# A change to a kernel

A Trainium2 kernel in Tile. Each change is traced through the code before it is run; then its result is given, and at the end why.

## The inputs

From the reference program:

~~~python
D_MODEL = 2048
BATCH = 1
SEQ = 512
DEPTH = 1
CHUNK = 64
N_MIXERS = 2
EPS = 1e-6
SSM_EXPAND = 2
D_INNER = SSM_EXPAND * D_MODEL
SSM_HEADDIM = 64
SSM_HEADS = D_INNER // SSM_HEADDIM
SSM_GROUPS = 8
SSM_HEADS_PER_GROUP = SSM_HEADS // SSM_GROUPS
SSM_STATE = 128
SSM_CONV = 4
SSD_CHUNK = CHUNK
CONV_DIM = D_INNER + 2 * SSM_GROUPS * SSM_STATE
SSM_IN = D_INNER + CONV_DIM + SSM_HEADS
DT_MIN = 1e-3
DT_MAX = 1e-1
POOL_EXPAND = 2
D_POOL = POOL_EXPAND * D_MODEL
POOL_WINDOWS = (2, 4, 8, 16)
POOL_GROUPS = len(POOL_WINDOWS)
POOL_GROUP_DIM = D_POOL // POOL_GROUPS
kernel_name = "hybrid_ssd_multiscale_pool_trunk"
_drawn_inputs = setup_inputs
def setup_inputs(seed: int = 0) -> dict:
    key = jax.random.key(seed)
    ks = jax.random.split(key, 20)
    n_a = (DEPTH + N_MIXERS - 1) // N_MIXERS
    n_b = DEPTH // N_MIXERS
    f32 = jnp.float32
    x = jax.random.normal(ks[0], (BATCH, SEQ, D_MODEL), f32)
    ln_g = 1.0 + 0.05 * jax.random.normal(ks[1], (DEPTH, D_MODEL), f32)
    final_g = 1.0 + 0.05 * jax.random.normal(ks[2], (D_MODEL,), f32)
    ssm_w_in = jax.random.normal(ks[3], (n_a, D_MODEL, SSM_IN), f32) * D_MODEL ** -0.5
    ssm_conv_w = jax.random.normal(ks[4], (n_a, SSM_CONV, CONV_DIM), f32) * SSM_CONV ** -0.5
    ssm_conv_b = 0.01 * jax.random.normal(ks[5], (n_a, CONV_DIM), f32)
    u_dt = jax.random.uniform(ks[6], (n_a, SSM_HEADS), f32)
    dt0 = jnp.exp(u_dt * (np.log(DT_MAX) - np.log(DT_MIN)) + np.log(DT_MIN))
    ssm_dt_bias = dt0 + jnp.log(-jnp.expm1(-dt0))
    ssm_a_log = jnp.log(jax.random.uniform(ks[7], (n_a, SSM_HEADS), f32, 1.0, 16.0))
    ssm_d = 1.0 + 0.1 * jax.random.normal(ks[8], (n_a, SSM_HEADS), f32)
    ssm_norm_g = 1.0 + 0.05 * jax.random.normal(ks[9], (n_a, D_INNER), f32)
    ssm_w_out = jax.random.normal(ks[10], (n_a, D_INNER, D_MODEL), f32) * D_INNER ** -0.5
    pool_w_in = jax.random.normal(ks[11], (n_b, D_MODEL, 2 * D_POOL), f32) * D_MODEL ** -0.5
    pool_w_group = jax.random.normal(ks[12], (n_b, POOL_GROUPS, POOL_GROUP_DIM, POOL_GROUP_DIM), f32) * POOL_GROUP_DIM ** -0.5
    pool_scale = 1.0 + 0.1 * jax.random.normal(ks[13], (n_b, D_POOL), f32)
    pool_w_out = jax.random.normal(ks[14], (n_b, D_POOL, D_MODEL), f32) * D_POOL ** -0.5
    return {"x": x, "ln_g": ln_g, "final_g": final_g,
            "ssm_w_in": ssm_w_in, "ssm_conv_w": ssm_conv_w, "ssm_conv_b": ssm_conv_b,
            "ssm_dt_bias": ssm_dt_bias, "ssm_a_log": ssm_a_log, "ssm_d": ssm_d,
            "ssm_norm_g": ssm_norm_g, "ssm_w_out": ssm_w_out,
            "pool_w_in": pool_w_in, "pool_w_group": pool_w_group,
            "pool_scale": pool_scale, "pool_w_out": pool_w_out}
def setup_inputs(seed=0):
    import zlib
    import numpy as np
    out = dict(_drawn_inputs(seed))
    spreads = {}
    factors = {'ssm_conv_b': 5.767}
    for name, (base, spread) in spreads.items():
        noise = np.random.default_rng([zlib.crc32(name.encode()), seed]).standard_normal(out[name].shape)
        drawn = base * np.exp(spread * noise) if base else spread * noise
        out[name] = __import__('jax').numpy.asarray(drawn.astype(out[name].dtype))
    for name, factor in factors.items():
        out[name] = (out[name] * factor).astype(out[name].dtype)
    return out
~~~

## The kernel

This version passes the check below.

~~~python
from contextlib import ExitStack
import numpy as np
import concourse.bass as bass
import concourse.tile as tile
from concourse import mybir
from concourse._compat import with_exitstack
from concourse.masks import make_identity
F32 = mybir.dt.float32
F32R = mybir.dt.float32r
AF = mybir.ActivationFunctionType
ALU = mybir.AluOpType
MANUAL = {mybir.EngineType.PE, mybir.EngineType.SP}
P = 128
L = 512
DM = 2048
KT = DM // P
DI = 4096
G = 8
H = 64
HD = 64
NC = L // P
UPG = 4
NU = G * UPG
EPS = 1e-6
@with_exitstack
def mamba_layer(ctx: ExitStack, tc: tile.TileContext, d: dict, out: bass.AP):
    nc = tc.nc
    V, S, T, Q = nc.vector, nc.scalar, nc.tensor, nc.gpsimd
    sl = slice(None)
    ctx.enter_context(tc.manual_schedule(engines=MANUAL))
    const = ctx.enter_context(tc.tile_pool(name="const", bufs=1))
    wp = ctx.enter_context(tc.tile_pool(name="wp", bufs=3))
    yp0 = ctx.enter_context(tc.tile_pool(name="yp0", bufs=2))
    dram = ctx.enter_context(tc.tile_pool(name="dram", bufs=1, space=bass.MemoryType.DRAM))
    def psum(name, bufs):
        return tc.tile_pool(name=name, bufs=bufs, space=bass.MemoryType.PSUM)
    ps_mm = ctx.enter_context(psum("ps_mm", 2))
    ph1 = ExitStack()
    sp = ph1.enter_context(tc.tile_pool(name="ssd", bufs=1))
    phx = ExitStack()
    xp = phx.enter_context(tc.tile_pool(name="xhat", bufs=1, side="right"))
    ps_tr = ph1.enter_context(psum("ps_tr", 2))
    ps_yd = ph1.enter_context(psum("ps_yd", 1))
    ps_yo = ph1.enter_context(psum("ps_yo", 1))
    ps_st = ph1.enter_context(psum("ps_st", 1))
    lng = const.tile([P, KT], F32, name="lng")
    S.dma_start(lng, d["lng"])
    one = const.tile([P, 1], F32, name="one")
    V.memset(one, 1.0)
    S.activation(one, one, AF.Identity)
    par = const.tile([P, 48 * 5 + 2 * NU], F32, name="par")
    convw = par[:, 0:192].rearrange("p (t k) -> p t k", k=4)
    convb = par[:, 192:240]
    dskip = par[:, 240:240 + NU]
    ng = par[:, 240 + NU:240 + 2 * NU]
    dab = const.tile([P, 2 * H], F32, name="dab")
    dtb, expa = dab[:, 0:H], dab[:, H:2 * H]
    def load_piece(src, shape, parts=1):
        raw = wp.tile(shape, F32, name="raw", bufs=2)
        n = shape[1] // parts
        for i in range(parts):
            nc.sync.dma_start(raw[:, i * n:(i + 1) * n, :], src[:, i * n:(i + 1) * n, :])
        return raw
    def split_piece(raw, shape, parts=1):
        hi = wp.tile(shape, F32R, name="hi")
        lo = wp.tile(shape, F32R, name="lo")
        n = shape[1] // parts
        for i in range(parts):
            c = slice(i * n, (i + 1) * n)
            S.copy(out=hi[:, c, :], in_=raw[:, c, :])
            V.tensor_tensor(out=lo[:, c, :], in0=raw[:, c, :], in1=hi[:, c, :], op=ALU.subtract)
        return hi, lo
    def rsqrt_small(dst, ssq, pool, n, width, tag, bufs=1):
        v = pool.tile([P, width], F32, name=f"{tag}_v", bufs=bufs)
        V.tensor_scalar(out=v, in0=ssq, scalar1=1.0 / n, scalar2=EPS, op0=ALU.mult, op1=ALU.add)
        r = pool.tile([P, width], F32, name=f"{tag}_r", bufs=bufs)
        S.activation(r, v, AF.Sqrt)
        V.reciprocal(r, r)
        t = pool.tile([P, width], F32, name=f"{tag}_t", bufs=bufs)
        V.tensor_tensor(out=t, in0=r, in1=r, op=ALU.mult)
        V.tensor_tensor(out=t, in0=t, in1=v, op=ALU.mult)
        V.tensor_scalar(out=t, in0=t, scalar1=-0.5, scalar2=1.5, op0=ALU.mult, op1=ALU.add)
        V.tensor_tensor(out=dst, in0=r, in1=t, op=ALU.mult)
    yscr = [dram.tile([P, UPG, L], F32, name=f"yscr{g}") for g in range(G)]
    cscr = dram.tile([H, L], F32, name="cscr")
    escr = dram.tile([H, 2 * P], F32, name="escr")
    seq = [("B", 0), ("C", 0)]
    for u in range(NU):
        if u % UPG == UPG - 1 and u + 1 < NU:
            seq += [("B", (u + 1) // UPG), ("C", (u + 1) // UPG)]
        seq += [("x", u), ("z", u)]
    tile_of = {"z": 0, "x": 32, "B": 64, "C": 72}
    at = {s: i for i, s in enumerate(seq)}
    WSH = [P, 8, P]
    OSH = [P, 2, L]
    NP = 2 * len(seq)
    pieces = {}
    def w_src(n):
        kind, i = seq[n // 2]
        return d["wi"][tile_of[kind] + i, :, (n % 2) * 8:(n % 2) * 8 + 8, :]
    def get_piece(n):
        if n in pieces:
            return
        if n < NP:
            pieces[n] = split_piece(load_piece(w_src(n), WSH), WSH)
        else:
            kb, s, k2 = (n - NP) // 8, (n - NP) // 2 % 4, n % 2
            if kb < G - 1:
                pieces[n] = split_piece(load_piece(d["wo"][kb, s, :, 2 * k2:2 * k2 + 2, :], OSH), OSH)
    xh = [xp.tile([P, L], F32R, name=f"xh{k}") for k in range(KT)]
    xl = [xp.tile([P, L], F32R, name=f"xl{k}") for k in range(KT)]
    xr2 = [sp.tile([P, L + 3], F32, name=f"xr{i}") for i in range(2)]
    xbuf = [("csb", 2, 0), ("csb", 2, 0), ("m", 1, 0), ("msh", 1, 0), ("msl", 1, 0)]
    def load_x(k2):
        name, bufs, _ = xbuf[k2 % 5]
        raw = sp.tile([P, 2, L], F32, name=name, bufs=bufs)
        n = 2 if k2 else 1
        for j in range(0, 2, n):
            nc.sync.dma_start(raw[:, j:j + n, :], d["xT"][:, 2 * k2 + j:2 * k2 + j + n, :])
        return raw
    def split_x(k2, raw):
        for j in range(2):
            k = 2 * k2 + j
            S.activation(xh[k], raw[:, j, :], AF.Identity, scale=lng[:, k:k + 1])
            V.scalar_tensor_tensor(out=xl[k], in0=raw[:, j, :], scalar=lng[:, k:k + 1],
                                   in1=xh[k].bitcast(F32), op0=ALU.mult, op1=ALU.subtract)
    sx = const.tile([P, L], F32, name="sx")
    def square_x(k2, raw):
        S.activation(raw, raw, AF.Square)
        for j in range(2):
            if k2 + j == 0:
                V.tensor_copy(out=sx, in_=raw[:, 0, :])
            else:
                V.tensor_tensor(out=sx, in0=sx, in1=raw[:, j, :], op=ALU.add)
    def mm_k(ps, w, k8, k):
        hi, lo = w
        T.matmul(ps, hi[:, k8, :], xh[k], start=k == 0, stop=False)
        T.matmul(ps, hi[:, k8, :], xl[k], start=False, stop=False)
        T.matmul(ps, lo[:, k8, :], xh[k], start=False, stop=k == KT - 1)
    ps_bc = ps_yd.tile([P, 2, L], F32, name="yd")
    w0, raws, xraw = {}, {}, {}
    def bc_raw(t, half):
        raws[t, half] = wp.tile(WSH, F32, name="raw", bufs=2)
        w0[t, half] = (wp.tile(WSH, F32R, name="hi"), wp.tile(WSH, F32R, name="lo"))
    def bc_load(t, half, c):
        nc.sync.dma_start(raws[t, half][:, c, :], w_src(2 * t + half)[:, c, :])
    def bc_split(t, half, c):
        raw, (hi, lo) = raws[t, half], w0[t, half]
        S.copy(out=hi[:, c, :], in_=raw[:, c, :])
        V.tensor_tensor(out=lo[:, c, :], in0=raw[:, c, :], in1=hi[:, c, :], op=ALU.subtract)
    q0, q1 = slice(0, 4), slice(4, 8)
    for t in range(2):
        bc_raw(t, 0)
    bc_load(0, 0, q0)
    xraw[0] = load_x(0)
    bc_load(1, 0, q0)
    xraw[1] = load_x(1)
    bc_load(0, 0, q1)
    bc_load(1, 0, q1)
    xraw[2] = load_x(2)
    for k in range(KT):
        if k == 0:
            bc_split(0, 0, q0)
            split_x(0, xraw[0])
            bc_split(1, 0, q0)
        elif k % 2 == 0:
            split_x(k // 2, xraw[k // 2])
        if k % 2 == 0:
            square_x(k // 2, xraw.pop(k // 2))
        if k == 2:
            for t in range(2):
                bc_split(t, 0, q1)
            xraw[3] = load_x(3)
        if k == 4:
            for t in range(2):
                bc_raw(t, 1)
                bc_load(t, 1, sl)
                if t == 0:
                    xraw[4] = load_x(4)
            xraw[5] = load_x(5)
        if k == 6:
            for t in range(2):
                bc_split(t, 1, q0)
            xraw[6] = load_x(6)
            xraw[7] = load_x(7)
        if k == 8:
            for t in range(2):
                bc_split(t, 1, q1)
        if k == 10:
            nc.sync.dma_start(par, d["par"])
            get_piece(4)
            nc.sync.dma_start(dab, d["dab"].partition_broadcast(P))
        if k == 12:
            get_piece(5)
        for t in range(2):
            mm_k(ps_bc[:, t, :], w0[t, k // 8], k % 8, k)
    ident = const.tile([P, P], F32, name="ident")
    make_identity(nc, ident)
    mask = const.tile([P, 3, P], F32, name="mask")
    Q.memset(mask, 1.0)
    for i in (0, 2):
        Q.affine_select(out=mask[:, i, :], in_=mask[:, i, :], compare_op=ALU.is_ge, fill=0.0, base=0,
                        pattern=[[1, P]], channel_multiplier=-1)
    tri = mask[:, 0, :]
    ones = const.tile([P, P], F32, name="ones")
    Q.memset(ones, 1.0)
    for x in xr2:
        Q.memset(x[:, 0:3], 0.0)
    rtok = const.tile([P, NC], F32, name="rtok")
    rbc = const.tile([P, L], F32, name="rbc")
    def x_norm():
        pssq = ps_tr.tile([P, L], F32, name="tr")
        for c in range(NC):
            T.matmul(pssq[:, c:c + 1], sx[:, c * P:(c + 1) * P], ones[:, 0:1], start=True, stop=True)
        rsqrt_small(rtok, pssq[:, 0:NC], const, DM, NC, "rx")
        diag = sp.tile([P, NC, P], F32, name="xs", bufs=2)
        for c in range(NC):
            V.tensor_scalar(out=diag[:, c, :], in0=ident, scalar1=rtok[:, c:c + 1], scalar2=None, op0=ALU.mult)
        def rest():
            prb = ps_tr.tile([P, L], F32, name="tr")
            for c in range(NC):
                T.matmul(prb[:, c * P:(c + 1) * P], ones, diag[:, c, :], start=True, stop=True)
            V.tensor_copy(out=rbc, in_=prb)
        return rest
    dt = const.tile([P, NC, H], F32, name="dt")
    cs = const.tile([P, NC, H], F32, name="cs")
    wl = const.tile([P, NC, H], F32, name="wl")
    win = const.tile([P, 2, H], F32, name="win")
    dts = {}
    def dt_load():
        wd = load_piece(d["wdt"], [P, KT, HD])
        wa = [sp.tile([P, KT // 2, P], F32R, name=n) for n in ("msh", "msl")]
        for i in range(2):
            c = slice(i * 8, i * 8 + 8)
            S.copy(out=wa[i][:, :, 0:H], in_=wd[:, c, :])
            V.tensor_tensor(out=wa[i][:, :, H:P], in0=wd[:, c, :], in1=wa[i][:, :, 0:H], op=ALU.subtract)
        dts["w"] = wa
    def dt_mm():
        ps = ps_tr.tile([P, L], F32, name="tr")
        for k in range(KT):
            w = dts["w"][k // 8][:, k % 8, :]
            T.matmul(ps, w, xh[k], start=k == 0, stop=False)
            T.matmul(ps, w, xl[k], start=False, stop=k == KT - 1)
        dr = sp.tile([P, L], F32, name="xs", bufs=2)
        V.tensor_tensor(out=dr, in0=ps, in1=rbc, op=ALU.mult)
        dts["r"] = dr
    def dt_softplus():
        pt = ps_tr.tile([P, NC, P], F32, name="tr")
        for c in range(NC):
            T.transpose(pt[:, c, :], dts["r"][:, c * P:(c + 1) * P], ident)
        t0 = sp.tile([P, NC, H], F32, name="z", bufs=2)
        t1 = sp.tile([P, NC, H], F32, name="y", bufs=2)
        t2 = sp.tile([P, NC, H], F32, name="z", bufs=2)
        V.tensor_tensor(out=t0, in0=pt[:, :, 0:H], in1=dtb.unsqueeze(1).to_broadcast([P, NC, H]), op=ALU.add)
        V.tensor_tensor(out=t0, in0=pt[:, :, H:P], in1=t0, op=ALU.add)
        V.scalar_tensor_tensor(out=t1, in0=t0, scalar=-1.0, in1=t0, op0=ALU.mult, op1=ALU.max)
        S.activation(t1, t1, AF.Exp, scale=-1.0)
        V.tensor_scalar(out=t2, in0=t1, scalar1=2.0, scalar2=None, op0=ALU.add)
        V.reciprocal(t2, t2)
        V.tensor_tensor(out=t1, in0=t1, in1=t2, op=ALU.mult)
        V.tensor_tensor(out=t2, in0=t1, in1=t1, op=ALU.mult)
        q = sp.tile([P, NC, H], F32, name="y", bufs=2)
        V.tensor_scalar(out=q, in0=t2, scalar1=1.0 / 17, scalar2=None, op0=ALU.mult)
        for n in (15, 13, 11, 9, 7, 5, 3):
            V.scalar_tensor_tensor(out=q, in0=q, scalar=1.0 / n, in1=t2, op0=ALU.add, op1=ALU.mult)
        V.scalar_tensor_tensor(out=q, in0=q, scalar=1.0, in1=t1, op0=ALU.add, op1=ALU.mult)
        V.tensor_scalar(out=t0, in0=t0, scalar1=0.0, scalar2=None, op0=ALU.max)
        V.scalar_tensor_tensor(out=dt, in0=q, scalar=2.0, in1=t0, op0=ALU.mult, op1=ALU.add)
        S.activation(expa, expa, AF.Exp)
        V.scalar_tensor_tensor(out=t1, in0=dt, scalar=-1.0, in1=expa.unsqueeze(1).to_broadcast([P, NC, H]),
                               op0=ALU.mult, op1=ALU.mult)
        dts["a"] = t1
    def dt_sums():
        pc = ps_tr.tile([P, NC, H], F32, name="tr")
        T.matmul(pc, tri, dts["a"], start=True, stop=True)
        V.tensor_copy(out=cs, in_=pc)
        pl = ps_tr.tile([P, NC, H], F32, name="tr")
        T.matmul(pl, ones, dts["a"], start=True, stop=True)
        V.tensor_tensor(out=wl, in0=pl, in1=cs, op=ALU.subtract)
        V.tensor_tensor(out=win[:, 0, :], in0=pl[:, 1, :], in1=wl[:, 0, :], op=ALU.add)
        V.tensor_copy(out=win[:, 1, :], in_=wl[:, 1, :])
        S.activation(win, win, AF.Exp)
    def dt_spread():
        pct = ps_tr.tile([H, NC, P], F32, name="tr")
        for c in range(NC):
            T.transpose(pct[:, c, :], cs[:, c, :], ident)
        cst = sp.tile([H, NC, P], F32, name="z", bufs=2)
        V.tensor_copy(out=cst, in_=pct)
        nc.sync.dma_start(cscr, cst.rearrange("h c l -> h (c l)"))
        ec = sp.tile([H, 2, P], F32, name="y", bufs=2)
        S.activation(ec[:, 0, :], cst[:, 2, :], AF.Exp)
        S.activation(ec[:, 1, :], cst[:, 3, :], AF.Exp, bias=cst[:, 2, P - 1:P])
        nc.sync.dma_start(escr, ec.rearrange("h c l -> h (c l)"))
    nconv = [0]
    def conv_silu(ps, t, name, bufs):
        xr = xr2[nconv[0] % 2]
        nconv[0] += 1
        V.tensor_tensor(out=xr[:, 3:L + 3], in0=ps, in1=rbc, op=ALU.mult)
        ca = sp.tile([P, L], F32, name=name, bufs=bufs)
        V.tensor_scalar(out=ca, in0=xr[:, 3:L + 3], scalar1=convw[:, t, 3:4], scalar2=convb[:, t:t + 1],
                        op0=ALU.mult, op1=ALU.add)
        for k in range(3):
            V.scalar_tensor_tensor(out=ca, in0=xr[:, k:k + L], scalar=convw[:, t, k:k + 1], in1=ca,
                                   op0=ALU.mult, op1=ALU.add)
        S.activation(ca, ca, AF.Silu)
        return ca
    def split(src, shape, name, bufs=1):
        hi = sp.tile(shape, F32R, name=name + "h", bufs=bufs)
        lo = sp.tile(shape, F32R, name=name + "l", bufs=bufs)
        S.copy(out=hi, in_=src)
        V.tensor_tensor(out=lo, in0=src, in1=hi, op=ALU.subtract)
        return hi, lo
    def mm3(o, a, b, sa, sb):
        T.matmul(o, a[0][sa], b[0][sb], start=True, stop=False)
        T.matmul(o, a[0][sa], b[1][sb], start=False, stop=False)
        T.matmul(o, a[1][sa], b[0][sb], start=False, stop=True)
    gr = [dict() for _ in range(G)]
    un = [dict() for _ in range(NU)]
    def g_b(g, ps):
        gr[g]["Bs"] = conv_silu(ps, 32 + g, "bc", 2)
        gr[g]["B"] = split(gr[g]["Bs"], [P, L], "bs")
    def g_bt(g):
        pbt = ps_tr.tile([P, 2, P], F32, name="tr")
        for c in range(2):
            T.transpose(pbt[:, c, :], gr[g]["Bs"][:, c * P:(c + 1) * P], ident)
        gr[g]["Bt"] = split(pbt, [P, 2, P], "bt", 2)
    def g_c(g, ps):
        gr[g]["C"] = split(conv_silu(ps, 40 + g, "bc", 2), [P, L], "cst", 2)
    def g_cb(g):
        cbm = sp.tile([P, 2, 3, P], F32, name="cbm")
        for i in range(2):
            pcb = ps_tr.tile([P, 3, P], F32, name="tr")
            s0 = slice(i * 2 * P, i * 2 * P + P)
            s1 = slice(i * 2 * P + P, (i + 1) * 2 * P)
            l2 = slice(i * 2 * P, (i + 1) * 2 * P)
            mm3(pcb[:, 0:2, :], gr[g]["B"], gr[g]["C"], (sl, s0), (sl, l2))
            mm3(pcb[:, 2, :], gr[g]["B"], gr[g]["C"], (sl, s1), (sl, s1))
            V.tensor_tensor(out=cbm[:, i], in0=pcb, in1=mask, op=ALU.mult)
        gr[g]["cbm"] = cbm
    def u_load(u):
        csb = sp.tile([P, 2, L], F32, name="csb", bufs=2)
        nc.sync.dma_start(csb, cscr[2 * u:2 * u + 2, :].partition_broadcast(P))
        ecs = sp.tile([P, 2 * P], F32, name="ecs", bufs=3)
        for hh in range(2):
            nc.sync.dma_start(ecs[hh * HD:hh * HD + HD, :], escr[2 * u + hh, :].partition_broadcast(HD))
        un[u]["csb"], un[u]["ecs"] = csb, ecs
    def u_decay(u):
        csb, h0, cbm = un[u]["csb"], 2 * u, gr[u // UPG]["cbm"]
        m = sp.tile([P, 2, 6 * P], F32, name="m")
        ma = m[:, :, 0:4 * P].rearrange("p c (h l) -> p c h l", h=2)
        mb = m[:, :, 4 * P:6 * P].rearrange("p c (h l) -> p c h l", h=2)
        for i in range(2):
            for hh in range(2):
                h = h0 + hh
                la = csb[:, hh, i * 2 * P:i * 2 * P + P]
                lb = csb[:, hh, i * 2 * P + P:(i + 1) * 2 * P]
                V.tensor_scalar(out=ma[:, i, hh, 0:P], in0=la, scalar1=cs[:, 2 * i, h:h + 1], scalar2=0.0,
                                op0=ALU.subtract, op1=ALU.min)
                V.tensor_scalar(out=ma[:, i, hh, P:2 * P], in0=lb, scalar1=wl[:, 2 * i, h:h + 1], scalar2=0.0,
                                op0=ALU.add, op1=ALU.min)
                V.tensor_scalar(out=mb[:, i, hh, :], in0=lb, scalar1=cs[:, 2 * i + 1, h:h + 1], scalar2=0.0,
                                op0=ALU.subtract, op1=ALU.min)
        S.activation(m, m, AF.Exp)
        for i in range(2):
            V.tensor_tensor(out=ma[:, i], in0=ma[:, i], op=ALU.mult,
                            in1=cbm[:, i, 0:2, :].rearrange("p b l -> p (b l)").unsqueeze(1).to_broadcast([P, 2, 2 * P]))
            V.tensor_tensor(out=mb[:, i], in0=mb[:, i], op=ALU.mult,
                            in1=cbm[:, i, 2, :].unsqueeze(1).to_broadcast([P, 2, P]))
        un[u]["ms"] = split(m, [P, 2, 6 * P], "ms")
    def u_x(u, ps):
        un[u]["xs"] = conv_silu(ps, u, "xs", 2)
    def u_xt(u):
        xs, h0 = un[u]["xs"], 2 * u
        pt = ps_tr.tile([P, NC, 2, HD], F32, name="tr")
        for c in range(NC):
            T.transpose(pt[:, c], xs[:, c * P:(c + 1) * P], ident)
        xd = sp.tile([P, NC, 2, HD], F32, name="xd")
        V.tensor_tensor(out=xd, in0=pt, in1=dt[:, :, h0:h0 + 2].unsqueeze(3).to_broadcast([P, NC, 2, HD]),
                        op=ALU.mult)
        xw = sp.tile([P, 2, 2, HD], F32, name="xw")
        V.tensor_tensor(out=xw, in0=xd[:, 0:2],
                        in1=win[:, :, h0:h0 + 2].unsqueeze(3).to_broadcast([P, 2, 2, HD]), op=ALU.mult)
        un[u]["xws"] = split(xw, [P, 2, 2, HD], "xws")
        un[u]["xdt"] = split(xd, [P, NC, 2, HD], "xdt")
    def u_state(u):
        pst = ps_st.tile([P, 2 * HD], F32, name="st")
        Bt, xw = gr[u // UPG]["Bt"], un[u]["xws"]
        terms = [(Bt[0], xw[0]), (Bt[0], xw[1]), (Bt[1], xw[0])]
        for c in range(2):
            for i, (a, b) in enumerate(terms):
                T.matmul(pst, a[:, c, :], b[:, c].rearrange("p h d -> p (h d)"), start=c + i == 0, stop=c + i == 3)
        un[u]["sts"] = split(pst, [P, 2 * HD], "sts")
    def u_yd(u, i):
        if i == 0:
            un[u]["pyd"] = ps_yd.tile([P, 2, 2, 2 * P], F32, name="yd")
        pyd, xs = un[u]["pyd"], un[u]["xs"]
        x, m = un[u]["xdt"], un[u]["ms"]
        terms = [(x[0], m[0]), (x[0], m[1]), (x[1], m[0])]
        for j, (a, b) in enumerate(terms):
            T.matmul(pyd[:, i].rearrange("p h l -> p (h l)"), a[:, 2 * i].rearrange("p h d -> p (h d)"),
                     b[:, i, 0:4 * P], start=j == 0, stop=False)
        for j, (a, b) in enumerate(terms):
            T.matmul(pyd[:, i, :, P:2 * P], a[:, 2 * i + 1].rearrange("p h d -> p (h d)"),
                     b[:, i, 4 * P:6 * P].rearrange("p (h l) -> p h l", h=2), start=False, stop=j == 2)
        if i == 1:
            y = sp.tile([P, L], F32, name="y", bufs=2)
            for hh in range(2):
                r = slice(hh * HD, hh * HD + HD)
                V.scalar_tensor_tensor(out=y[r].rearrange("p (c l) -> p c l", c=2),
                                       in0=xs[r].rearrange("p (c l) -> p c l", c=2),
                                       scalar=dskip[r, u:u + 1], in1=pyd[r, :, hh, :],
                                       op0=ALU.mult, op1=ALU.add)
            un[u]["y"] = y
    def u_z(u, ps):
        z = sp.tile([P, L], F32, name="z", bufs=2)
        V.tensor_tensor(out=z, in0=ps, in1=rbc, op=ALU.mult)
        S.activation(z, z, AF.Silu)
        un[u]["z"] = z
    def u_yo(u):
        y, ecs = un[u]["y"], un[u]["ecs"]
        pyo = ps_yo.tile([P, 2 * P], F32, name="yo")
        mm3(pyo, un[u]["sts"], gr[u // UPG]["C"], (sl,), (sl, slice(2 * P, L)))
        V.tensor_tensor(out=ecs, in0=pyo, in1=ecs, op=ALU.mult)
        V.tensor_tensor(out=y[:, 2 * P:L], in0=y[:, 2 * P:L], in1=ecs, op=ALU.add)
        V.tensor_tensor(out=y, in0=y, in1=un[u]["z"], op=ALU.mult)
        nc.sync.dma_start(yscr[u // UPG][:, u % UPG, :], y)
        sq = sp.tile([P, L], F32, name="z", bufs=2)
        if u == 0:
            S.activation(sx, y, AF.Square)
        else:
            S.activation(sq, y, AF.Square)
            V.tensor_tensor(out=sx, in0=sx, in1=sq, op=ALU.add)
    ev = {}
    def add(step, f, *a):
        ev.setdefault(step, []).append((f, a))
    for g in range(G):
        b = at["B", g] * KT
        if g:
            add(b + 25, g_bt, g)
            add(b + 52, g_cb, g)
    for u in range(NU):
        b = at["x", u] * KT
        if u > 1:
            add(b - 14, u_load, u)
            add(b + 5, u_decay, u)
            add(b + 25, u_xt, u)
            add(b + 33, u_state, u)
            add(b + 34, u_yd, u, 0)
            add(b + 36, u_yd, u, 1)
            add(b + 42, u_yo, u)
        elif u == 1:
            add(b + 6, u_load, u)
            add(b + 21, u_decay, u)
            add(b + 25, u_xt, u)
            add(b + 33, u_state, u)
            add(b + 34, u_yd, u, 0)
            add(b + 36, u_yd, u, 1)
            add(b + 42, u_yo, u)
        else:
            add(b + 34, u_xt, u)
            add(b + 40, u_decay, u)
            add(b + 42, u_state, u)
            add(b + 50, u_yd, u, 0)
            add(b + 51, u_yd, u, 1)
            add(b + 55, u_yo, u)
    def run(step):
        for f, a in ev.pop(step, ()):
            f(*a)
    def finish(n, ps):
        kind, i = seq[n]
        {"B": g_b, "C": g_c, "x": u_x, "z": u_z}[kind](i, ps)
    def load_y(kb, pool):
        yh, yl = [], []
        for k2 in range(2):
            yr = pool.tile([P, 2, L], F32, name="yr", bufs=1)
            nc.sync.dma_start(yr, yscr[kb][:, 2 * k2:2 * k2 + 2, :])
            h = pool.tile([P, 2, L], F32R, name="yh", bufs=2)
            lo = pool.tile([P, 2, L], F32R, name="yl", bufs=2)
            for j in range(2):
                kk = kb * 4 + k2 * 2 + j
                S.activation(h[:, j, :], yr[:, j, :], AF.Identity, scale=ng[:, kk:kk + 1])
                V.scalar_tensor_tensor(out=lo[:, j, :], in0=yr[:, j, :], scalar=ng[:, kk:kk + 1],
                                       in1=h[:, j, :].bitcast(F32), op0=ALU.mult, op1=ALU.subtract)
                yh.append(h[:, j, :])
                yl.append(lo[:, j, :])
        return yh, yl
    ys = {}
    def first_y():
        ys[0] = load_y(0, yp0)
    add(len(seq) * KT - 24, first_y)
    b0 = 2 * KT
    st = {}
    def norm_a():
        st["rest"] = x_norm()
    def norm_b():
        st["rest"]()
        finish(0, ps_bc[:, 0, :])
        finish(1, ps_bc[:, 1, :])
    add(b0 + 3, dt_load)
    add(b0 + 5, norm_a)
    add(b0 + 14, norm_b)
    add(b0 + 16, dt_mm)
    add(b0 + 17, g_bt, 0)
    add(b0 + 20, dt_softplus)
    add(b0 + 24, g_cb, 0)
    add(b0 + 30, dt_sums)
    add(b0 + 32, dt_spread)
    add(b0 + 32, u_load, 0)
    for n in range(2, len(seq)):
        ps = None
        for k in range(KT):
            if k % 8 == 0:
                get_piece(2 * n + k // 8 + 2)
            run(n * KT + k)
            if ps is None:
                ps = ps_mm.tile([P, L], F32, name="mm")
            mm_k(ps, pieces[2 * n + k // 8], k % 8, k)
            if k % 8 == 7:
                del pieces[2 * n + k // 8]
        finish(n, ps)
    phx.close()
    op = ctx.enter_context(tc.tile_pool(name="op", bufs=1, side="right"))
    acc = [op.tile([P, DM], F32, name=f"acc{t}") for t in range(NC)]
    step = len(seq) * KT
    def mm_o(ps, y, w, t):
        tt = slice(t * P, (t + 1) * P)
        for k in range(4):
            hi, lo = w[k // 2]
            hi, lo = hi[:, k % 2, :], lo[:, k % 2, :]
            T.matmul(ps, y[0][k][:, tt], hi, start=k == 0, stop=False)
            T.matmul(ps, y[0][k][:, tt], lo, start=False, stop=False)
            T.matmul(ps, y[1][k][:, tt], hi, start=False, stop=k == 3)
    def y_norm():
        pssq = ps_tr.tile([P, L], F32, name="tr")
        for c in range(NC):
            T.matmul(pssq[:, c:c + 1], sx[:, c * P:(c + 1) * P], ones[:, 0:1], start=True, stop=True)
        rsqrt_small(ry, pssq[:, 0:NC], const, DI, NC, "ry")
    ry = const.tile([P, NC], F32, name="ry")
    ps_o = ps_mm
    add(max(ev) + 8, y_norm)
    wlast = []
    def last_piece(i):
        s, k2 = i // 2, i % 2
        raw = load_piece(d["wo"][G - 1, s, :, 2 * k2:2 * k2 + 2, :], OSH)
        hi = fp.tile(OSH, F32R, name=f"hi{i}")
        lo = fp.tile(OSH, F32R, name=f"lo{i}")
        S.copy(out=hi, in_=raw)
        V.tensor_tensor(out=lo, in0=raw, in1=hi, op=ALU.subtract)
        wlast.append((hi, lo))
    for kb in range(G - 1):
        for s in range(4):
            n0 = NP + (kb * 4 + s) * 2
            for t in range(NC):
                if t % 2 == 0:
                    get_piece(n0 + 2 + t // 2)
                    if kb == G - 2:
                        last_piece(2 * s + t // 2)
                if s == 1 and t == 0:
                    ys[kb + 1] = load_y(kb + 1, yp0 if kb % 2 else op)
                for k in range(4):
                    run(step)
                    step += 1
                c = slice(s * L, (s + 1) * L)
                a = acc[t][:, c]
                if kb == 1:
                    xt = fp.tile([P, L], F32, name="xt", bufs=3)
                    nc.sync.dma_start(xt, d["x"][t * P:(t + 1) * P, c])
                    V.scalar_tensor_tensor(out=a, in0=a, scalar=ry[:, t:t + 1], in1=xt, op0=ALU.mult, op1=ALU.add)
                ps = ps_o.tile([P, L], F32, name="mm")
                mm_o(ps, ys[kb], (pieces[n0], pieces[n0 + 1]), t)
                if kb == 0:
                    S.copy(out=a, in_=ps)
                else:
                    V.scalar_tensor_tensor(out=a, in0=ps, scalar=ry[:, t:t + 1], in1=a, op0=ALU.mult, op1=ALU.add)
            del pieces[n0], pieces[n0 + 1]
        if kb == 0:
            assert not ev
            ph1.close()
            ps_o = ctx.enter_context(psum("ps_o", 6))
            fp = ctx.enter_context(tc.tile_pool(name="fp", bufs=1))
            fg = fp.tile([P, DM], F32, name="fg")
            nc.sync.dma_start(fg, d["fg"].partition_broadcast(P))
    kb = G - 1
    for t in range(NC):
        ss = fp.tile([P, 4], F32, name="ss", bufs=2)
        for s in range(4):
            ps = ps_o.tile([P, L], F32, name="mm")
            mm_o(ps, ys[kb], wlast[2 * s:2 * s + 2], t)
            a = acc[t][:, s * L:(s + 1) * L]
            V.scalar_tensor_tensor(out=a, in0=ps, scalar=ry[:, t:t + 1], in1=a, op0=ALU.mult, op1=ALU.add)
            sq = fp.tile([P, L], F32, name="sq", bufs=2)
            S.activation(sq, a, AF.Square, accum_out=ss[:, s:s + 1])
            V.tensor_tensor(out=a, in0=a, in1=fg[:, s * L:(s + 1) * L], op=ALU.mult)
        s1 = fp.tile([P, 1], F32, name="s1", bufs=2)
        V.tensor_reduce(out=s1, in_=ss, axis=mybir.AxisListType.X, op=ALU.add)
        ro = fp.tile([P, 1], F32, name="ro", bufs=2)
        rsqrt_small(ro, s1, fp, DM, 1, "ro", 2)
        for i in range(2):
            c = slice(i * (DM // 2), (i + 1) * (DM // 2))
            if i == 0:
                V.tensor_scalar(out=acc[t][:, c], in0=acc[t][:, c], scalar1=ro, scalar2=None, op0=ALU.mult)
            else:
                S.activation(acc[t][:, c], acc[t][:, c], AF.Identity, scale=ro)
            nc.sync.dma_start(out[t * P:(t + 1) * P, c], acc[t][:, c])
def layout(x, ln_g, final_g, w_in, conv_w, conv_b, dt_bias, a_log, dsk, norm_g, w_out):
    c = np.ascontiguousarray
    w = w_in[0]
    return {
        "x": c(x[0]),
        "xT": c(x[0].T.reshape(KT, P, L).transpose(1, 0, 2)),
        "lng": c(ln_g[0].reshape(KT, P).T),
        "fg": c(final_g),
        "wi": c(w[:, :10240].reshape(KT, P, 80, P).transpose(2, 1, 0, 3)),
        "wdt": c(w[:, 10240:].reshape(KT, P, H).transpose(1, 0, 2)),
        "par": c(np.concatenate([conv_w[0].reshape(4, 48, P).transpose(2, 1, 0).reshape(P, 192),
                                 conv_b[0].reshape(48, P).T, np.repeat(dsk[0], HD).reshape(NU, P).T,
                                 norm_g[0].reshape(NU, P).T], axis=1)),
        "dab": c(np.concatenate([dt_bias[0], a_log[0]])),
        "wo": c(w_out[0].reshape(G, 4, P, 4, L).transpose(0, 3, 2, 1, 4)),
    }
def kernel(x, ln_g, final_g, ssm_w_in, ssm_conv_w, ssm_conv_b, ssm_dt_bias, ssm_a_log, ssm_d,
           ssm_norm_g, ssm_w_out, **unused):
    import concourse.bacc as bacc
    from concourse.bass_utils import run_bass_kernel_spmd
    arrays = layout(*[np.asarray(a) for a in (x, ln_g, final_g, ssm_w_in, ssm_conv_w, ssm_conv_b,
                                              ssm_dt_bias, ssm_a_log, ssm_d, ssm_norm_g, ssm_w_out)])
    nc = bacc.Bacc("TRN2", target_bir_lowering=False, num_devices=1)
    d = {n: nc.dram_tensor(f"in_{n}", a.shape, mybir.dt.from_np(a.dtype), kind="ExternalInput").ap()
         for n, a in arrays.items()}
    out = nc.dram_tensor("out", (L, DM), F32, kind="ExternalOutput").ap()
    with tile.TileContext(nc) as tc:
        mamba_layer(tc, d, out)
    r = run_bass_kernel_spmd(nc, [{f"in_{n}": a for n, a in arrays.items()}], core_ids=[0])
    return r.results[0]["out"].reshape(1, L, DM)
~~~

## The check

Each version is built for the chip and then run in the instruction-level simulator with its race detector on. The run must end, and the outputs must be finite and agree with the reference within bounds. A version can fail by a data race, a semaphore race, a deadlock, NaN or inf, wrong values, a read of memory that it has not written, or a refusal by the build. The simulator fills memory that was never written with NaN and refuses most reads of bytes that still belong to an earlier tile. Tile gives a tile its slot at its first write; tiles of one tag take their slots in the order in which the code first writes them, while other ready work may be reordered; a deadlock over slots is found when the kernel is built. The race detector takes semaphore waits and drains, with what follows from them, as order. Queue order serves between TensorE's matmuls and transposes, except in the row-tile case below; on another engine it does not order a compute instruction's write after an earlier compute instruction's read, whatever the distance. It also counts as data races, when nothing orders them, two engines on one PSUM bank and 32-partition quadrant, reads included; two matmuls from different row tiles of one tiling mode into one bank and quadrant; and two Pool instructions in which different Q7 cores both read or both write the same 16 partitions, the cores being counted from each operand's start partition. A wait on an engine's compute instruction covers its earlier compute instructions. Most reads of SBUF or PSUM bytes last written under another tensor's name are refused, padding included.

## Change 1, to the kernel above

~~~diff
--- before.py
+++ after.py
@@ -442,27 +442,27 @@
         b = at["x", u] * KT
         if u > 1:
             add(b - 14, u_load, u)
-            add(b + 5, u_decay, u)
+            add(b + (5 if u > 2 else 14), u_decay, u)
             add(b + 25, u_xt, u)
             add(b + 33, u_state, u)
             add(b + 34, u_yd, u, 0)
             add(b + 36, u_yd, u, 1)
             add(b + 42, u_yo, u)
         elif u == 1:
-            add(b + 6, u_load, u)
-            add(b + 21, u_decay, u)
+            add(b + 13, u_load, u)
             add(b + 25, u_xt, u)
+            add(b + 31, u_decay, u)
             add(b + 33, u_state, u)
-            add(b + 34, u_yd, u, 0)
-            add(b + 36, u_yd, u, 1)
-            add(b + 42, u_yo, u)
+            add(b + 44, u_yd, u, 0)
+            add(b + 45, u_yd, u, 1)
+            add(b + 48, u_yo, u)
         else:
             add(b + 34, u_xt, u)
-            add(b + 40, u_decay, u)
-            add(b + 42, u_state, u)
-            add(b + 50, u_yd, u, 0)
-            add(b + 51, u_yd, u, 1)
-            add(b + 55, u_yo, u)
+            add(b + 52, u_decay, u)
+            add(b + 53, u_state, u)
+            add(b + 61, u_yd, u, 0)
+            add(b + 62, u_yd, u, 1)
+            add(b + 66, u_yo, u)
     def run(step):
         for f, a in ev.pop(step, ()):
             f(*a)
@@ -487,7 +487,7 @@
     ys = {}
     def first_y():
         ys[0] = load_y(0, yp0)
-    add(len(seq) * KT - 24, first_y)
+    add(len(seq) * KT - 60, first_y)
     b0 = 2 * KT
     st = {}
     def norm_a():
@@ -503,9 +503,9 @@
     add(b0 + 17, g_bt, 0)
     add(b0 + 20, dt_softplus)
     add(b0 + 24, g_cb, 0)
-    add(b0 + 30, dt_sums)
-    add(b0 + 32, dt_spread)
-    add(b0 + 32, u_load, 0)
+    add(b0 + 42, dt_sums)
+    add(b0 + 44, dt_spread)
+    add(b0 + 44, u_load, 0)
     for n in range(2, len(seq)):
         ps = None
         for k in range(KT):
@@ -553,8 +553,8 @@
             for t in range(NC):
                 if t % 2 == 0:
                     get_piece(n0 + 2 + t // 2)
-                    if kb == G - 2:
-                        last_piece(2 * s + t // 2)
+                if kb > 2 and s % 2 and t == 1:
+                    last_piece(2 * (kb - 3) + s // 2)
                 if s == 1 and t == 0:
                     ys[kb + 1] = load_y(kb + 1, yp0 if kb % 2 else op)
                 for k in range(4):
~~~

### Trace

Step 1. The hunks, in the diff's order.
- Unit u>1: `u_decay` moves from b+5 to b+14 for u=2 only. It touches tags `csb`, `m`, `msh`/`msl` and tile `cbm`.
- Unit u=1: `u_load` goes from b+6 to b+13, `u_decay` from b+21 to b+31, `u_yd` to b+44 and b+45, `u_yo` to b+48. Tags `csb`, `ecs`, `ms`, `yd`, `y`, `yo`. `u_xt` stays at b+25 and `u_state` at b+33.
- Unit u=0: `u_decay` to b+52, `u_state` to b+53, `u_yd` to b+61 and b+62, `u_yo` to b+66. `u_xt` stays at b+34.
- `first_y` goes from 24 to 60 steps before the end. Tags `yr`, `yh`, `yl`.
- `dt_sums` goes from b0+30 to b0+42; `dt_spread` and `u_load(0)` from b0+32 to b0+44. Tiles `cs`, `wl`, `win`, `cscr`, `escr`, tags `z`, `y`.
- `last_piece` is spread over kb=3..6. Tags `raw`, `hi0`..`hi7`, `lo0`..`lo7`.

Step 2. Real step numbers. `seq` begins B0, C0, x0, z0, x1, z1, x2, z2, B1, C1, x3, so at x0=2, x1=4, x2=6, x3=10. With KT=16, b is 32, 64, 96 and 160. `b0 = 2 * KT` is 32.
- dt chain: `dt_load` 35, `norm_a` 37, `norm_b` 46, `dt_mm` 48, `g_bt(0)` 49, `dt_softplus` 52, `g_cb(0)` 56, `dt_sums` 74, `dt_spread` 76, `u_load(0)` 76.
- u0: xt 66, decay 84, state 85, yd 93 and 94, yo 98.
- u1: load 77, xt 89, decay 95, state 97, yd 108 and 109, yo 112.
- u2: load 82, decay 110, xt 121, state 129, yd 130 and 132, yo 138.
- `finish` runs for x0 after 47, z0 after 63, x1 after 79, z1 after 95, x2 after 111.

Step 3. u=2 decay at 110. Does the single-buffered `msh`/`msl` still turn over? ms0 is written at 84 and read at 93 and 94; ms1 is written at 95 and read at 108 and 109; ms2 is written at 110. Each write follows the last read in code order. `m` is consumed by its own `split` within each call. This place holds.

Step 4. `csb` has two slots. Loads come at 76, 77 and 82, but `u_decay(0)`, the last reader of csb0, comes at 84. The SP queue is in manual order, so the load at 82 stands until VectorE has read csb0. Does that reader need a later SP instruction? It needs csb0 (loaded at 76), `cs` and `wl` (74), `cbm` (56) and the free slot of `m`. PE at steps 82 to 84 uses pieces 10 and 11, fetched at 64 and 72. No cycle forms; it costs waiting only.

Step 5. `xdth`/`xdtl` have one slot each. xdt0 is written in `u_xt(0)`, and `u_yd(0)` reads it at 93 and 94, while `u_xt(1)` writes xdt1 at 89. The writers are ScalarE and VectorE, which are not in `MANUAL`. PE between 89 and 94 needs ms0 and xdt0, not xdt1, so PE reaches 94 and releases the slot. The PSUM tile `pt` of `u_xt(1)` is freed by the `xd` multiply, which precedes the blocked split. The wait ends.

Step 6. `stsh`/`stsl` likewise: `u_state(1)` at 97 splits into the slot that `u_yo(0)` reads at 98. PE's `pst` needs only the split of 85 to be finished, and `u_yo(0)` needs sts0. PE passes 98 and the split follows. No cycle.

Step 7. Tags `z`, `y` and `xs`, two slots each.
- `z`: t0 and t2 (52), z0 (63), cst (76), z1 (95), sq1 (112). At 95 cst is done while z0 lives on to 98, so a slot is free.
- `y`: t1 and q (52), ec (76), y0 (94), y1 (109). t1 is `dts["a"]`, last read at 74. There is room.
- `xs`: diag, xs0, dr, xs1 (79), xs2 (111). xs0 is last read at 94, before 111.
`ecs` has three slots and its fourth load comes at 146, after yo0 at 98.

Step 8. Next question: who writes what `u_xt(0)` reads at step 66? It reads `un[0]["xs"]` (after 47), `dt` (52) and `win`: `V.tensor_tensor(out=xw, in0=xd[:, 0:2], in1=win[:, :, h0:h0 + 2]...)`. The only writers of `win` are in `dt_sums`: `V.tensor_tensor(out=win[:, 0, :], ...)`, `V.tensor_copy(out=win[:, 1, :], in_=wl[:, 1, :])` and `S.activation(win, win, AF.Exp)`.

`run(step)` calls `dt_sums` at step 74. Before the change it was at 62, four steps ahead of `u_xt(0)`. Now the read is issued at 66, eight steps before the first write. `win = const.tile([P, 2, H], ...)` is allocated above, but no memset or DMA fills it.

Could reordering rescue it? Dependencies follow traced order: the read at 66 precedes the write, so the only edge between them makes the write wait for the read. Nothing can make this read see the later value. The tile also gets its slot only at its first write, so the read names bytes that hold nothing of `win`.

Step 9. Do other readers of `dt_sums` products come too early? `cs` and `wl` are first read by `u_decay(0)` at 84, and `cscr` and `escr` by `u_load(0)`, added to step 76 right after `dt_spread`. Those hold. `u_xt(1)` at 89 reads `win` after 74. Only unit 0 is exposed, through `add(b + 34, u_xt, u)`, which did not move with the chain.

Step 10. `first_y` at 80·16−60=1220 reads `yscr[0]`, whose last piece was stored by `u_yo(3)` at 202. `yp0` is its own pool. `max(ev)` is 1290 from `u_yo(31)`, so `y_norm` runs at 1298, within kb=0's steps 1280 to 1343.

Step 11. `last_piece(2 * (kb - 3) + s // 2)` with kb=3..6 and s=1,3 gives 0,1 then 2,3, then 4,5 and 6,7. Each index occurs once, in order, matching `wlast[2 * s:2 * s + 2]`. `fp` is open from the end of kb=0. `raw` rotates after its two split instructions. This hunk holds.

Step 12. Weighing. The slot inversions of steps 4 to 6 only wait. The read of `win` at step 66, ahead of every write, is certain on every schedule. It should be met as a read of memory never written. Less likely forms are NaN through xws0 and the state product, or a stall in the build, because the tile has no slot when read and its first write must wait for that read. The forecast is a failure by an unwritten read.

Verdict before the run: it reads memory that it has not written, or goes out of bounds (chance of passing: 3 in 100).

### Result

The version read memory that it had not written, or went out of bounds.

~~~text
RuntimeError: Attempt to read data for sbuf tensor win_377 (id: 79) accessed memory that's uninitialized
~~~

## Trying a fix

Step 8 found this fault: `win_377` is the tile `win`, which `u_xt(0)` reads at step 66, before `dt_sums` at 74. The unmoved `add(b + 34, u_xt, u)` must follow `dt_sums` yet precede `u_state(0)` at 85; `b + 46` keeps the chain's delay.

~~~diff
--- before.py
+++ after.py
@@ -458,5 +458,5 @@
             add(b + 48, u_yo, u)
         else:
-            add(b + 34, u_xt, u)
+            add(b + 46, u_xt, u)
             add(b + 52, u_decay, u)
             add(b + 53, u_state, u)
~~~

`u_xt(0)` now runs at step 78, after all writes of `win` at 74 and before `u_state(0)` at 85 and `u_yd(0)` at 93. Its `tr` tile joins the rotation after `dt_spread`, whose tile is copied out, and xs0 stays held until 94, before xs2 at 111. The single `xdt` and `sts` slots and the early csb2 load still only wait. A hidden slot deadlock is the remaining risk, and it looks small. Chance of passing: 90 in 100.

The patched version passed the check.

The pass confirms that moving `u_xt(0)` to step 78 removes the refusal and that no second fault was hidden under it; the patched version was not run on a chip. The patch cures the fault and keeps every move of the change. It gives up twelve steps of lead before `u_state(0)`. Any offset from `b + 43` to `b + 52` also follows `dt_sums` and precedes `u_state(0)`. No run tested the other hunks alone.

## Why change 1 failed

The deciding rule comes from Tile and the check: dependencies follow traced order, so the bytes that an instruction reads must be written earlier in that order, and the simulator refuses most reads of bytes never written. Before the change `dt_sums` ran at 62, which protected the same `u_xt` line. A chip would be harmed: unit 0's `xw` would be scaled by whatever those SBUF bytes held, and through `u_state` and `u_yo` this reaches the output (not run).

The trace in hindsight. Step 8 decided it, with the right cause.

Step 4 is false in "PE at steps 82 to 84 uses pieces 10 and 11": those steps are k=2 to 4 of n=5, so `pieces[2 * n + k // 8]` gives piece 10 alone, and piece 11 is first used at 88. Its conclusion stands. Step 9 is false in "`cs` and `wl` are first read by `u_decay(0)` at 84": `dt_sums` itself reads both at 74, after writing them, and `dt_spread` reads `cs` at 76 in `T.transpose(pct[:, c, :], cs[:, c, :], ident)`. These reads also follow the writes, so its conclusion stands too.

The result settles the doubt of step 12 between an unwritten read, NaN and a build stall: the program was built and the read was refused. The trace named no second fault, and the patched version keeps the moves judged in steps 3 to 7, 10 and 11 and passes. No step rested on left-out lines.

To carry over. When a producer is moved later in a step table such as `add(step, f, ...)`, compute the step of each reader of every tile it writes, including readers whose lines did not change, and check that each comes, in traced order, after the writes whose values it needs. Where two entries share a step, the order of the `add` calls decides.
